# A change to a kernel

A Trainium2 kernel in raw Bass. Each change is traced through the code before it is run; then its result is given, and at the end why.

## The inputs

From the reference program:

~~~python
D_MODEL = 1024
BATCH = 1
SEQ = 512
DEPTH = 1
DEC_BATCH = 8
DEC_SEQ = 1
PAST_LEN = 1024
PAGE_SIZE = 128
LRU_WIDTH = D_MODEL // 2
LRU_BLOCKS = 8
LRU_BLOCK = LRU_WIDTH // LRU_BLOCKS
CONV_WIDTH = 4
LRU_C = 8.0
N_HEADS = 8
N_KV_HEADS = 2
HEAD_DIM = 64
Q_PER_KV = N_HEADS // N_KV_HEADS
ATTN_WIDTH = N_HEADS * HEAD_DIM
KV_WIDTH = N_KV_HEADS * HEAD_DIM
WINDOW = 128
BLOCK = 128
MIX_WIDTH = LRU_WIDTH + ATTN_WIDTH
IN_WIDTH = 2 * LRU_WIDTH + ATTN_WIDTH + 2 * KV_WIDTH
SPLITS = (LRU_WIDTH, 2 * LRU_WIDTH, 2 * LRU_WIDTH + ATTN_WIDTH, 2 * LRU_WIDTH + ATTN_WIDTH + KV_WIDTH)
N_GROUPS = 4
EXPERTS_PER_GROUP = 8
N_EXPERTS = N_GROUPS * EXPERTS_PER_GROUP
TOP_K = 2
D_EXPERT = D_MODEL // 4
DEEPNORM_ALPHA = (2.0 * DEPTH) ** 0.25
DEEPNORM_BETA = (8.0 * DEPTH) ** -0.25
LN_EPS = 1e-5
RMS_EPS = 1e-6
kernel_name = 'hymba_rglru_swa_sink_hier_moe_deepnorm_step'
~~~

The reference program's inputs, by name, type and shape:

~~~text
x_prompt: float32 [1, 512, 1024]
x_sample: float32 [8, 1, 1024]
c_prompt: float32 [1, 1024]
c_sample: float32 [8, 1024]
state_conv: float32 [1, 8, 3, 512]
state_h: float32 [1, 8, 512]
cache_k: float32 [1, 8, 128, 2, 64]
cache_v: float32 [1, 8, 128, 2, 64]
w_ada: float32 [1, 1024, 6144]
b_ada: float32 [1, 6144]
w_in: float32 [1, 1024, 1792]
conv_w: float32 [1, 4, 512]
conv_b: float32 [1, 512]
w_rg_a: float32 [1, 8, 64, 64]
b_rg_a: float32 [1, 8, 64]
w_rg_x: float32 [1, 8, 64, 64]
b_rg_x: float32 [1, 8, 64]
lru_lambda: float32 [1, 512]
sinks: float32 [1, 8]
g_lru: float32 [1, 512]
g_attn: float32 [1, 512]
w_out: float32 [1, 1024, 1024]
ln1_g: float32 [1, 1024]
ln1_b: float32 [1, 1024]
w_group: float32 [1, 1024, 4]
b_group: float32 [1, 4]
w_router: float32 [1, 4, 1024, 8]
b_router: float32 [1, 4, 8]
w_gate: float32 [1, 32, 1024, 256]
w_up: float32 [1, 32, 1024, 256]
w_down: float32 [1, 32, 256, 1024]
ln2_g: float32 [1, 1024]
ln2_b: float32 [1, 1024]
~~~

## The kernel

This version passes the check below. Parts that the changes do not touch are left out, as marked.

~~~python
import concourse.bass as bass
from concourse import mybir
from contextlib import ExitStack
F32 = mybir.dt.float32
BF16 = mybir.dt.bfloat16
I32 = mybir.dt.int32
U32 = mybir.dt.uint32
ALU = mybir.AluOpType
ACT = mybir.ActivationFunctionType
AX = mybir.AxisListType
P = 128
D = 1024
KD = D // P
T = 512
NS = 8
NT = T + NS
TT = T // P
HALF = 256
NC = NS + 1
# ... lines 20 to 27 left out
NG, EPG, NE = 4, 8, 32
DE = 256
NA, NB = EPG, (NE - EPG) // 2
NU = NA + NB
# ... lines 32 to 39 stand in the diff
LATER = LATER_A + LATER_B
ALPHA = 2.0 ** 0.25
LN_EPS = 1e-5
# ... lines 43 to 45 left out
NOWHERE = 1 << 20
# ... lines 47 to 50 left out
def build(nc, A, O):
    ctx = ExitStack()
    with ctx:
        base = (nc.sbuf_base + 63) // 64 * 64
# ... lines 55 to 62 left out
        def row(name, shape, region, off, dt=F32):
            return place(name, shape, at[region] + off, dt)
# ... lines 65 to 74 left out
        def late(name, shape, dt=F32):
            n = 4
            for d in shape[1:]:
                n *= d
            t = row(name, shape, "w", late_at[0], dt)
            late_at[0] += (n + 31) // 32 * 32
            assert late_at[0] <= size["w"]
            return t
        x_tok = row("x_tok", [P, TT + 1, D], "x", 0)
# ... lines 84 to 96 left out
        X = [row("X0", [P, D], "y", 0), row("X1", [P, D], "m", 16384)]
        ln2b = row("ln2b", [P, D], "y", 12288)
        XT = row("XT", [P, KD, P], "y", 8192)
        silu_g = row("silu_g", [P, DE], "w", 24576)
        z = row("z", [P, DE], "w", 25600)
        zT = row("zT", [P, 2, P], "w", 26624)
        yo = row("yo", [P, D], "y", 4096)
# ... lines 104 to 114 left out
        mod = row("mod", [P, 5, D], "m", 0)
        sq = row("sq", [P, FW, NT], "h", 0)
        smod = row("smod", [NS, 4, D], "h", 0)
# ... lines 118 to 142 left out
        rs = row("rs", [P, 264], "r", 96448)
        gb = row("gb", [P, D], "r", 67584)
        EXW = 2 * KD * DE + 2 * D
# ... lines 146 to 154 stand in the diff
        ones_bf = small("ones_bf", [P, P], BF16)
        ones = small("ones", [P, 32])
# ... lines 157 to 180 left out
        st2 = small("st2", [P, TT + 1, 4])
        eps2 = small("eps2", [P, 1])
        hot = small("hot", [P, TT + 1, NE], BF16)
        wt = small("wt", [P, TT + 1, 2])
# ... lines 185 to 190 left out
        uend = late("uend", [P, NU])
        uend_i = late("uend_i", [P, NU], I32)
# ... lines 193 to 195 left out
        sgrid = row("sgrid", [P, NSTEP], "y", 4608)
# ... lines 197 to 211 left out
        place_i = late("place_i", [P, 2, NSTEP], I32)
        arm_i = late("arm_i", [P, NSTEP], I32)
        before = late("before", [P, LATER_A, LATER_B])
# ... lines 215 to 226 stand in the diff
        step_hot = row("step_hot", [P, (TT + 1) * 2, NSTEP], "w", 13312)
        empty = row("empty", [P, NSTEP], "w", 15360)
        later_half = row("later_half", [P, NSTEP], "w", 15616)
# ... lines 230 to 242 stand in the diff
        y_dram = nc.dram_tensor("y_dram", (2 * NT, D), F32).ap()
        def sem(name):
            return ctx.enter_context(nc.semaphore(name))
        c_in, x_in, small_in, kv_in, brow_in, wrg_in = (sem(n) for n in ("c_in", "x_in", "small_in", "kv_in", "brow_in", "wrg_in"))
        ada_in = [sem(f"ada_in{i}") for i in range(4)]
        ada2_in = [sem(f"ada2_in{i}") for i in range(4)]
        win_in = [sem(f"win_in{i}") for i in range(3)]
        wout_in, mod_in, smod_in, lnp_in, wr_in = (sem(n) for n in ("wout_in", "mod_in", "smod_in", "lnp_in", "wr_in"))
        wA_in, wB_in = [sem(f"wA_in{i}") for i in range(ABUF)], [sem(f"wB_in{i}") for i in range(BBUF)]
        dA_in, dB_in = [sem(f"dA_in{i}") for i in range(ABUF)], [sem(f"dB_in{i}") for i in range(BBUF)]
        consts, kz_zero = sem("consts"), sem("kz_zero")
        csil_ready, cT_ps, cT_ready = sem("csil_ready"), sem("cT_ps"), sem("cT_ready")
        xT_ps, xT_v, xT_a, xs_ps = sem("xT_ps"), sem("xT_v"), sem("xT_a"), sem("xs_ps")
        small_ps, small_ready = sem("small_ps"), sem("small_ready")
        ada_used, m_ready, m_stored = sem("ada_used"), sem("m_ready"), sem("m_stored")
        mT_ps, mT_ready = sem("mT_ps"), sem("mT_ready")
# ... lines 259 to 273 left out
        yg_ready, L_ps, A_ps, L_ready, A_used = (sem(n) for n in (
            "yg_ready", "L_ps", "A_ps", "L_ready", "A_used"))
        var_ready, std_ready, norm_ready, xhat_ready, x1_ready, h2_ready = (sem(n) for n in (
            "var_ready", "std_ready", "norm_ready", "xhat_ready", "x1_ready", "h2_ready"))
        h2_stored, x1_stored = [sem("h2_stored0"), sem("h2_stored1")], sem("x1_stored")
        h2T_ps, h2T_v, h2T_a, lgT_ps, lgT_ready, lg_ps = (sem(n) for n in (
            "h2T_ps", "h2T_v", "h2T_a", "lgT_ps", "lgT_ready", "lg_ps"))
        top_ready, top_exp, hot_ready, rank_ps, rows_ready, slot_ready = (sem(n) for n in (
            "top_ready", "top_exp", "hot_ready", "rank_ps", "rows_ready", "slot_ready"))
        place_ps, idx_made, count_ps, steps_ready = (sem(n) for n in (
            "place_ps", "idx_made", "count_ps", "steps_ready"))
        idx_ready = sem("idx_ready")
        X_in = [sem(f"X_in{j}") for j in range(2)]
        XT_ps, XT_v, XT_a, gu_ps, silu_done, z_ready, zT_ps, zT_ready, y_ps, y_v, y_a = (sem(n) for n in (
# ... lines 288 to 299 stand in the diff
        MIX = [(i, t, P if t < TT else NS) for i, t in enumerate([*range(TT - 1), TT, TT - 1])]
        block = ctx.enter_context(nc.Block())
# ... lines 302 to 307 left out
        def _(sp):
            sp.dma_start(crow[0:NS, :], A["c_sample"][:, :]).then_inc(c_in, 16)
            sp.dma_start(crow[NS:NC, :], A["c_prompt"][:, :]).then_inc(c_in, 16)
            wa = A["w_ada"][0].rearrange("(p k) n -> p k n", k=KD)
            for j in range(KD):
                if j == 2:
                    sp.dma_start(x_tok[:, 0:TT, :], A["x_prompt"][0].rearrange("(t p) d -> p t d", p=P)).then_inc(x_in, 16)
# ... lines 315 to 359 left out
            for n, i in enumerate((2, 4, 3)):
                sp.dma_start(mod[:, n, :], m_dram[NS:NC, i, :].broadcast_to((P, D))).then_inc(mod_in, 16)
            sp.dma_start(mod[:, 3, :], A["ln1_g"].broadcast_to((P, D))).then_inc(mod_in, 16)
            sp.dma_start(mod[:, 4, :], A["ln1_b"].broadcast_to((P, D))).then_inc(mod_in, 16)
# ... lines 364 to 368 left out
            for n, i in enumerate((2, 4, 3)):
                sp.dma_start(smod[:, n, :], m_dram[0:NS, i, :]).then_inc(smod_in, 16)
            sp.wait_ge(O_stored, 2 * TT)
            sp.dma_start(wr[:, :, 0:NG], pair_rows(A["w_group"][0])).then_inc(wr_in, 16)
# ... lines 373 to 383 stand in the diff
            load_b(1, 0)
            sp.wait_ge(lg_ps, 1)
            sp.wait_ge(h2_stored[0], 16 * (TT // 2 + 1))
            sp.wait_ge(h2_stored[1], 16 * (TT // 2))
            load_b(1, 1)
# ... lines 389 to 394 stand in the diff
                    sp.dma_start(to[:, 0:KD * DE], g).then_inc(got, 16)
                    sp.dma_start(to[:, KD * DE:GU], u_).then_inc(got, 16)
# ... lines 397 to 403 left out
            for n in range(LATER):
# ... lines 405 to 416 left out
                for a in range(ABUF):
                    with sp.If(place == a):
                        sp.wait_ge(y_ps, free)
                        later_expert(e, wA[a], (False, True), dA_in[a])
                for b in range(BBUF):
                    with sp.If(place == ABUF + b):
# ... lines 423 to 445 stand in the diff
            def link(ins):
                steps[0] += 1
                ins.then_inc(pool_step, 1)
                pool.wait_ge(pool_step, steps[0])
            def step(ins):
                steps[0] += 1
                ins.then_inc(pool_step, 1)
# ... lines 453 to 466 left out
            pool.affine_select(out=ident[:, :], in_=ident[:, :], compare_op=ALU.not_equal, fill=1.0, base=0,
                               pattern=[[-1, P]], channel_multiplier=1).then_inc(consts, 1)
            step(pool.affine_select(out=mask[:, 0, :], in_=mask[:, 0, :], compare_op=ALU.is_ge, fill=NEG, base=0,
                                    pattern=[[1, P]], channel_multiplier=-1))
            step(pool.affine_select(out=mask[:, 1, :], in_=mask[:, 1, :], compare_op=ALU.is_ge, fill=NEG, base=0,
                                    pattern=[[-1, P]], channel_multiplier=1))
            step(pool.affine_select(out=tri[:, :], in_=tri[:, :], compare_op=ALU.is_gt, fill=0.0, base=0,
                                    pattern=[[1, P]], channel_multiplier=-1))
# ... lines 475 to 501 left out
            def late_bias_and_states():
# ... lines 503 to 508 left out
                rows_ = tails[:, :, :].rearrange("r f p -> r (f p)")
# ... lines 510 to 516 left out
                for n in range(2):
                    pool.dma_start(O[8 + n][0, :, WIN - 1].rearrange("b k d -> b (k d)"), knv[:, n, :]).then_inc(state_done, 16)
# ... lines 519 to 527 left out
            for rows_, n, got in ((mod, P, None), (smod, NS, smod_in)):
                if got is not None:
                    pool.wait_ge(got, 48)
                link(pool.tensor_tensor(gb[0:n, :], rows_[0:n, 1, :], mod[0:n, 4, :], ALU.mult))
                link(pool.tensor_tensor(rows_[0:n, 2, :], rows_[0:n, 2, :], gb[0:n, :], ALU.add))
# ... lines 533 to 539 stand in the diff
            link(pool.tensor_copy(sgrid[:, :], sgrid_i[:, :]))
            link(pool.iota(lanes_i[:, :], pattern=[[1, P]], base=0, channel_multiplier=0))
            link(pool.tensor_copy(lanes_f[:, :], lanes_i[:, :]))
# ... lines 543 to 548 stand in the diff
                pool.wait_ge(consts, 3)
                return values if len(values) > 1 else values[0]
            def first_gather(s):
                pool.indirect_dma_start(X[s][:, :], None, h_dram[:, :], bass.IndirectOffsetOnAxis(ap=idx_all[:, 0, s:s + 1], axis=0),
                                        bounds_check=NT - 1, oob_is_err=False).then_inc(X_in[s], 16)
            def gather(s, j, n):
                pool.tensor_copy(gidx[:, j:j + 1], idx_all[:, 0, bass.ds(s, 1)]).then_inc(idx_ready, 1)
                pool.wait_ge(idx_ready, counted(n + 1))
# ... lines 557 to 569 stand in the diff
                scatter(s)
            first_gather(0)
            first_gather(1)
            with pool.Fori(0, MINSTEP // 4) as i:
                for j in range(4):
# ... lines 575 to 586 stand in the diff
            pool.tensor_tensor(mark[:, :], mark[:, :], mark[:, :], ALU.add).then_inc(experts_done, 1)
        @block.scalar
        def _(act):
            steps = [0]
            def link(ins):
                steps[0] += 1
                ins.then_inc(act_step, 1)
                act.wait_ge(act_step, steps[0])
            act.wait_ge(c_in, 32)
            act.activation(csil[:, :], crow[:, :], ACT.Silu).then_inc(csil_ready, 1)
            act.dma_start(prm[0:16, :], A["conv_w"][0].rearrange("k (f p) -> (k f) p", p=P)).then_inc(small_in, 16)
# ... lines 598 to 723 left out
            def xhat(i, t, n):
# ... lines 725 to 727 left out
                act.activation(x_tok[0:n, t, :], u[0:n, i % 2, :], ACT.Identity, scale=st1[0:n, 2:3],
                               bias=st1[0:n, 3:4]).then_inc(xhat_ready, 1)
            def copy_h2T(i, t, n):
                act.wait_ge(h2T_ps, 2 * i + 2)
                act.activation(h2T[:, 4:8, t * P:t * P + n], B[5][:, :].rearrange("p (k m) -> p k m", m=P)[:, :, 0:n], ACT.Copy).then_inc(h2T_a, 1)
# ... lines 733 to 740 left out
            act.wait_ge(top_ready, 1)
            act.activation(gt[:, 1, :, :], gt[:, 0, :, :], ACT.Exp).then_inc(top_exp, 1)
# ... lines 743 to 752 stand in the diff
                act.activation(zT[:, :, :], B[4][:, 0:2 * P].rearrange("p (k m) -> p k m", m=P), ACT.Copy).then_inc(zT_ready, 1)
# ... lines 754 to 780 stand in the diff
            def link(ins):
                steps[0] += 1
                ins.then_inc(dve_step, 1)
                dve.wait_ge(dve_step, steps[0])
            def step(ins):
                steps[0] += 1
                ins.then_inc(dve_step, 1)
            def settle():
                dve.wait_ge(dve_step, steps[0])
            dve.wait_ge(cT_ps, 1)
            dve.wait_ge(consts, 3)
            dve.tensor_copy(cT[:, :, 0:NC], B[7][:, 0:KD * 16].rearrange("p (k c) -> p k c", c=16)[:, :, 0:NC]).then_inc(cT_ready, 1)
            for k in range(0, KD, 2):
                dve.wait_ge(xT_ps, k + 1)
                dve.tensor_copy(hT[:, k, 0:T], B[k % 4][:, :]).then_inc(xT_v, 1)
# ... lines 796 to 1126 left out
            link(dve.tensor_copy(rank_i[:, 0, :, :], rank[:, :, :]))
            step(dve.tensor_tensor(rank_i[:, 1, :, :], rank_i[:, 0, :, :], shift_i[:, :, :], ALU.arith_shift_right))
            link(dve.scalar_tensor_tensor(out=base_of[:, :, :], in0=rank[:, :, :], scalar=float(LANE), in1=base_of[:, :, :],
# ... lines 1130 to 1136 stand in the diff
                return v.rearrange("p t (c a) -> p (t c) a", a=1).broadcast_to((P, (TT + 1) * 2, n))
            step(dve.tensor_tensor(step_hot[:, :, :], sgrid[:, :].rearrange("p (a s) -> p a s", a=1).broadcast_to((P, (TT + 1) * 2, NSTEP)),
                                   pairs(step_i[:, :, :], NSTEP), ALU.is_equal))
# ... lines 1140 to 1142 left out
            dve.tensor_tensor(step_hot[:, :, :], step_hot[:, :, :], pairs(pair_id[:, :, :], NSTEP), ALU.mult).then_inc(slot_ready, 1)
# ... lines 1144 to 1148 left out
            dve.wait_ge(place_ps, 1)
            step(dve.tensor_scalar(empty[:, :], B[3][:, 0:NSTEP], 0.5, float(NOWHERE), ALU.is_lt, ALU.mult))
            step(dve.tensor_scalar(later_half[:, :], B[3][:, 0:NSTEP], NT + 0.5, float(-NT), ALU.is_gt, ALU.mult))
# ... lines 1152 to 1157 stand in the diff
                                   start_a.rearrange("p (i j) -> p i j", j=1).broadcast_to((P, LATER_A, LATER_B)), ALU.is_lt))
            step(dve.tensor_reduce(loads[:, 0, 0:LATER_A], before[:, :, :], AX.X, ALU.add))
            link(dve.tensor_reduce(loads[:, 0, LATER_A:LATER], before[:, :, :].rearrange("p i j -> p j i"), AX.X, ALU.add))
# ... lines 1161 to 1183 left out
            link(dve.tensor_scalar(place_i[:, :, :], unit_i[:, :, :], 1, None, ALU.bitwise_and))
            step(dve.scalar_tensor_tensor(out=arm_i[:, :], in0=place_i[:, 0, :], scalar=float(BBUF), in1=place_i[:, 1, :],
# ... lines 1186 to 1199 stand in the diff
            def copy_XT(n):
# ... lines 1201 to 1254 stand in the diff
            pe.wait_ge(csil_ready, 1)
            for k in range(KD):
                last = pe.transpose(B[7][:, 16 * k:16 * k + NC], csil[:, k::KD], ident[0:NC, 0:NC])
            last.then_inc(cT_ps, 1)
            def modulation(chunks):
                for j in chunks:
# ... lines 1261 to 1267 left out
                    else:
                        pe.wait_ge(ada_in[j] if j < 4 else yy_in[j - 4], 16)
# ... lines 1270 to 1534 left out
            pe.wait_ge(slot_ready, 1)
            for t, n in TILES:
                for c in range(2):
# ... lines 1538 to 1543 stand in the diff
                last.then_inc(XT_ps, 1)
            def lanes(a, b):
                return [wA[a], wA[a], wB[b][:, 0, :], wB[b][:, 1, :]]
            def one(n):
                arm = pe.value_load(arm_i[0:1, bass.ds(n, 1)], min_val=0, max_val=ABUF * BBUF - 1)
                need_a = pe.value_load(wneed[0:1, 0, bass.ds(n, 1)], min_val=32, max_val=16 * NA + 16)
                need_b = pe.value_load(wneed[0:1, 1, bass.ds(n, 1)], min_val=64, max_val=32 * NB)
                for a in range(ABUF):
                    for b in range(BBUF):
                        with pe.If(arm == BBUF * a + b):
                            pe.wait_ge(XT_v, n + 1)
                            pe.wait_ge(XT_a, n + 1)
                            pe.wait_ge(wA_in[a], need_a)
                            pe.wait_ge(wB_in[b], need_b)
                            for k in range(KD):
                                for g, w in enumerate(lanes(a, b)):
                                    gu = w[:, 0:GU].rearrange("p (c k f) -> p c k f", c=2, k=KD)
                                    last = pe.matmul(B[2][32 * g:32 * g + 32, :], XT[:, k, 32 * g:32 * g + 32],
                                                     gu[:, :, k, :], start=(k == 0), stop=(k == KD - 1))
                            last.then_inc(gu_ps, 1)
                parity = pe.value_load(odd[0:1, :, :].rearrange("p a b -> p (a b)")[:, bass.ds(n, 1)], min_val=0, max_val=1)
                for p in range(2):
                    with pe.If(parity == 1 - p):
                        pe.wait_ge(X_in[p], 8 * n + (24 if p == 0 else 16))
                        transpose_X(p, 0)
                        pe.wait_ge(z_ready, n + 1)
                        for k in range(2):
                            last = pe.transpose(B[4][:, k * P:(k + 1) * P], z[:, k::2], ident[:, :])
                        last.then_inc(zT_ps, 1)
                        transpose_X(p, 1)
                for a in range(ABUF):
# ... lines 1575 to 1582 stand in the diff
                                for c in range(2):
                                    dn = GU + k * D + c * 512
                                    for g, w in enumerate(lanes(a, b)):
                                        last = pe.matmul(B[5 + c][32 * g:32 * g + 32, :], zT[:, k, 32 * g:32 * g + 32],
                                                         w[:, dn:dn + 512], start=(k == 0), stop=(k == 1))
                            last.then_inc(y_ps, 1)
            pe.wait_ge(steps_ready, 1)
            pe.wait_ge(X_in[0], 16)
# ... lines 1591 to 1611 stand in the diff
        "ln2_g", "ln2_b"]
_OUTS = [(1, T, D), (NS, 1, D), (1, 1, CW - 1, W), (1, 1, W), (1, 1, WIN, NKV, HD), (1, 1, WIN, NKV, HD),
         (1, NS, CW - 1, W), (1, NS, W), (1, NS, WIN, NKV, HD), (1, NS, WIN, NKV, HD)]
def kernel(**inputs):
# ... lines 1616 to 1619 left out
    arrays, A, O = {}, {}, []
    for name in _INS:
        a = np.ascontiguousarray(inputs[name])
        arrays[f"in_{name}"] = a
        A[name] = nc.dram_tensor(f"in_{name}", a.shape, mybir.dt.from_np(a.dtype), kind="ExternalInput").ap()
    for i, shape in enumerate(_OUTS):
        O.append(nc.dram_tensor(f"out_{i}", shape, F32, kind="ExternalOutput").ap())
# ... lines 1627 to 1629 left out
~~~

## The check

Each version is built for the chip and then run in the instruction-level simulator with its race detector on. The run must end, and the outputs must be finite and agree with the reference within bounds. A version can fail by a data race, a semaphore race, a deadlock, NaN or inf, wrong values, a read of memory that it has not written, or a refusal by the build. The simulator fills memory that was never written with NaN and refuses most reads of bytes that still belong to an earlier tile.

## Change 1, to the kernel above

~~~diff
--- before.py
+++ after.py
@@ -32,8 +32,10 @@
 WA, WB = 64, 32
 MAXSTEP = max((2 * NT + (WA - 1) * NA) // WA, (2 * NT + (WB - 1) * NB) // WB)
 MINSTEP = max(NA, NB)
-NSTEP = MAXSTEP + 2
+NSTEP = (MAXSTEP + 2 + 15) // 16 * 16
 LANE = 64
+SD = NS * D // P
+PS = P // NS
 assert NSTEP <= LANE
 ABUF, BBUF = 2, 2
 LATER_A, LATER_B = NA - ABUF, NB - BBUF
@@ -146,9 +148,27 @@
         GU = 2 * KD * DE
         wA = [row("wA0", [P, EXW], "r", 0), row("wA1", [P, EXW], "r", 4 * EXW)]
         wB = [row("wB0", [P, 2, EXW], "x", 0), row("wB1", [P, 2, EXW], "r", 8 * EXW)]
-        yy = row("yy", [P, TT + 1, 2, D], "r", 0)
-        wdiag = row("wdiag", [P, TT + 1, 2, P], "r", 65536)
-        yout = row("yout", [P, 2, D], "w", 0)
+        yy = [row(f"yy{t}", [P, 2, D], "r", 8192 * t) for t in range(TT - 1)] + [row(f"yy{TT - 1}", [P, 2, D], "h", 0)]
+        yout = row("yout", [P, TT, D], "r", 24576)
+        spare = row("spare", [P, D], "r", 40960)
+        scaled_ = row("scaled_", [P, 2, D], "r", 49152)
+        gate_row = row("gate_row", [P, D], "w", 0)
+        ysam = row("ysam", [P, D], "w", 4096)
+        wl = row("wl", [P, NSTEP], "w", 16896)
+        tok_hot = row("tok_hot", [P, T], "w", 17408)
+        per_row = row("per_row", [P, P], "w", 19456)
+        aident = row("aident", [P, P], "w", 19968)
+        sam = row("sam", [P, 4, SD], "w", 20480)
+        ys = row("ys", [P, 2, SD], "w", 21504)
+        sf = row("sf", [P, 2, SD], "w", 22016)
+        ssum = row("ssum", [P, 8], "w", 22528)
+        w_now = row("w_now", [P, 1], "w", 22560)
+        last_step_f = row("last_step_f", [P, 1], "w", 22592)
+        tok_last = row("tok_last", [P, TT], "w", 22624)
+        of_last = row("of_last", [P, NSTEP], "w", 22656)
+        is_last = row("is_last", [P, NSTEP], "w", 22848)
+        no_sample = row("no_sample", [P, NSTEP], "w", 23040)
+        no_prompt = row("no_prompt", [P, NSTEP], "w", 23232)
         ident = small("ident", [P, P])
         mask = small("mask", [P, 2, P])
         tri = small("tri", [P, P], BF16)
@@ -215,12 +235,12 @@
         turn_of = late("turn_of", [P, LATER])
         loads = late("loads", [P, 2, LATER])
         loads_i = late("loads_i", [P, 4, LATER], I32)
-        sorted_ = row("sorted_", [P, LATER, LATER], "y", 8800)
+        sorted_ = row("sorted_", [P, LATER, LATER], "y", 8960)
         wneed = late("wneed", [P, 2, NSTEP], I32)
         steps_i = late("steps_i", [P, 1], I32)
         steps_f = late("steps_f", [P, 1])
         ends_i = late("ends_i", [P, 2, 3], I32)
-        idx_all = late("idx_all", [P, 2, NSTEP], I32)
+        idx_all = late("idx_all", [P, 3, NSTEP], I32)
         lane_i = late("lane_i", [P, TT + 1, 2], I32)
         step_i = late("step_i", [P, TT + 1, 2], I32)
         lane_hot = row("lane_hot", [P, (TT + 1) * 2, P], "w", 8192)
@@ -230,13 +250,14 @@
         lanes_i = row("lanes_i", [P, P], "w", 15872, I32)
         lanes_f = row("lanes_f", [P, P], "w", 16384)
         gidx = late("gidx", [P, 2], I32)
-        sidx = late("sidx", [P, 1], I32)
+        sidx = late("sidx", [P, 2], I32)
         mark = small("mark", [P, 1])
         code_a = small("code_a", [P, (LATER_A + ABUF - 1) // ABUF * ABUF], I32)
         odd = small("odd", [P, (NSTEP + 1) // 2, 2], I32)
         code_b = small("code_b", [P, LATER_B], I32)
         code = small("code", [P, LATER])
-        B = [ctx.enter_context(nc.psum_tensor(f"B{i}", [P, 512], F32)) for i in range(8)]
+        PB = [ctx.enter_context(nc.psum_tensor(f"PB{i}", [P, 2, 512], F32)) for i in range(4)]
+        B = [PB[i // 2][:, i % 2, :] for i in range(8)]
         m_dram = nc.dram_tensor("m_dram", (NC, 6, D), F32).ap()
         h_dram = nc.dram_tensor("h_dram", (NT, D), F32).ap()
         x1_dram = nc.dram_tensor("x1_dram", (NT, D), F32).ap()
@@ -288,12 +309,13 @@
             "XT_ps", "XT_v", "XT_a", "gu_ps", "silu_done", "z_ready", "zT_ps", "zT_ready", "y_ps", "y_v", "y_a"))
         y_out = sem("y_out")
         experts_done, yy_in, out_ready, out_done = sem("experts_done"), [sem(f"yy_in{i}") for i in range(TT + 1)], sem("out_ready"), [sem("out_done0"), sem("out_done1")]
-        wdiag_ready, ysum_ps, gated = (sem(n) for n in ("wdiag_ready", "ysum_ps", "gated"))
+        ysum_ps = sem("ysum_ps")
         state_done, cache_done = sem("state_done"), sem("cache_done")
         dve_step, act_step, pool_step = sem("dve_step"), sem("act_step"), sem("pool_step")
         ORDER = [0, 8, 1, 9, 2, 10, 3, 11, 12, 13, 4, 5, 6, 7]
         WCH = [0, 4, 1, 5, 6, 2, 3]
         GELU_AT, K_AT = 10, 8
+        PAIR = [1, 0, 2, 3]
         LAST = [max(q for q in range(len(ORDER)) if ORDER[q] // 2 == c) for c in WCH]
         HALVES = [(0, HALF), (HALF, NT - HALF)]
         TILES = [(t, P) for t in range(TT)] + [(TT, NS)]
@@ -373,11 +395,19 @@
             for g in range(NG):
                 sp.dma_start(wr[:, :, NG + g * EPG:NG + (g + 1) * EPG], pair_rows(A["w_router"][0, g])).then_inc(wr_in, 16)
             for i, t, n in MIX:
+                if i == TT:
+                    sp.wait_ge(rows_ready, 3)
+                    for c in range(2):
+                        for b in range(TT):
+                            sp.dma_start(y_dram[c * NT + b * P:c * NT + (b + 1) * P, :], X[0][:, :]).then_inc(x1_stored, 16)
                 sp.wait_ge(h2_ready, i + 1)
                 sp.dma_start(h_dram[t * P:t * P + n, :], h2[0:n, i % 2, :]).then_inc(h2_stored[i % 2], 16)
                 sp.wait_ge(x1_ready, i + 1)
                 sp.dma_start(x1_dram[t * P:t * P + n, :], x_tok[0:n, t, :]).then_inc(x1_stored, 16)
-            sp.wait_ge(x1_stored, 16 * (TT + 1))
+            sp.wait_ge(L_ps, TT + 1)
+            sp.wait_ge(A_ps, TT)
+            sp.dma_start(gate_row[:, :], m_dram[NS:NC, 5, :].broadcast_to((P, D))).then_inc(smod_in, 16)
+            sp.wait_ge(x1_stored, 16 * (3 * TT + 1))
             load_b(0, 0)
             load_b(0, 1)
             sp.wait_ge(lgT_ps, 2)
@@ -389,6 +419,12 @@
             sp.wait_ge(steps_ready, 1)
             sp.dma_start(mod[:, 3, :], A["ln2_g"].broadcast_to((P, D))).then_inc(lnp_in, 16)
             sp.dma_start(ln2b[:, :], A["ln2_b"].broadcast_to((P, D))).then_inc(lnp_in, 16)
+            sp.dma_start(sam[:, 0, :], x1_dram[T:NT, :].rearrange("r (q d) -> (r q) d", d=SD)).then_inc(lnp_in, 16)
+            for r in range(NS):
+                sp.dma_start(sam[PS * r:PS * (r + 1), 1, :], m_dram[r, 5, :].rearrange("(q d) -> q d", d=SD)).then_inc(lnp_in, 16)
+            for n, a in ((2, "ln2_g"), (3, "ln2_b")):
+                for r in range(NS):
+                    sp.dma_start(sam[PS * r:PS * (r + 1), n, :], A[a][0].rearrange("(q d) -> q d", d=SD)).then_inc(lnp_in, 16)
             def later_expert(e, to, parts, got):
                 g, u_, d = (w[bass.ds(e, 1)].rearrange("a p k f -> p (a k f)") for w in (wg_d, wu_d, wd_d))
                 if parts[0]:
@@ -423,23 +459,25 @@
                         sp.wait_ge(y_ps, free)
                         for q in range(2):
                             later_expert(e + q, wB[b][:, q, :], (False, True), dB_in[b])
-            last_step = sp.value_load(uend_i[0:1, NU - 2:NU - 1], min_val=1, max_val=MAXSTEP)
-            sp.wait_ge(y_ps, last_step)
-            sp.dma_start(mod[:, 0, :], m_dram[NS:NC, 5, :].broadcast_to((P, D))).then_inc(lnp_in, 16)
-            sp.dma_start(smod[:, 3, :], m_dram[0:NS, 5, :]).then_inc(lnp_in, 16)
-            sp.dma_start(x_tok[:, 0:TT, :], x1_dram[0:T, :].rearrange("(t p) d -> p t d", p=P)).then_inc(lnp_in, 16)
-            sp.dma_start(x_tok[0:NS, TT, :], x1_dram[T:NT, :]).then_inc(lnp_in, 16)
+            nsteps = sp.value_load(steps_i[0:1, 0:1], min_val=MINSTEP, max_val=MAXSTEP)
+            for unit in (NA - 2, NU - 2):
+                last_step = sp.value_load(uend_i[0:1, unit:unit + 1], min_val=1, max_val=MAXSTEP)
+                sp.wait_ge(y_ps, last_step)
+            sp.dma_start(x_tok[:, 0:TT, :], x1_dram[0:T, :].rearrange("(t p) d -> p t d", p=P)).then_inc(yy_in[TT], 16)
+            sp.wait_ge(y_out, 32 * nsteps - 32)
+            for t in range(TT):
+                sp.dma_start(yy[t][:, :, :], y_dram.rearrange("(c n) d -> n c d", c=2)[t * P:(t + 1) * P, :, :]).then_inc(yy_in[t], 16)
             sp.wait_ge(experts_done, 1)
-            for t, n in TILES:
-                for c in range(2):
-                    sp.dma_start(yy[0:n, t, c, :], y_dram[c * NT + t * P:c * NT + t * P + n, :]).then_inc(yy_in[t], 16)
+            for c in range(2):
+                sp.dma_start(ys[:, c, :], y_dram[c * NT + T:c * NT + NT, :].rearrange("r (q d) -> (r q) d", d=SD)).then_inc(lnp_in, 16)
             yp = O[0][0].rearrange("(t p) d -> t p d", p=P)
-            for t, n in TILES:
+            for t in range(TT):
                 sp.wait_ge(out_ready, t + 1)
-                dst = yp[t] if t < TT else O[1].rearrange("b s d -> (b s) d")
-                sp.dma_start(dst, yout[0:n, t % 2, :]).then_inc(out_done[t % 2], 16)
-            sp.wait_ge(out_done[0], 16 * (TT // 2 + 1))
-            sp.wait_ge(out_done[1], 16 * (TT // 2))
+                sp.dma_start(yp[t], yout[:, t, :]).then_inc(out_done[0], 16)
+            sp.wait_ge(out_ready, TT + 1)
+            sp.dma_start(O[1].rearrange("b s (q d) -> (b s q) d", d=SD), sf[:, 0, :]).then_inc(out_done[1], 16)
+            sp.wait_ge(out_done[0], 16 * TT)
+            sp.wait_ge(out_done[1], 16)
         @block.gpsimd
         def _(pool):
             steps = [0]
@@ -533,7 +571,12 @@
                 pool.tensor_tensor(rows_[0:n, 1, :], rows_[0:n, 1, :], mod[0:n, 3, :], ALU.mult).then_inc(rows_ready, 1)
             pool.wait_ge(L_ps, TT + 1)
             pool.wait_ge(A_ps, TT)
-            step(pool.memset(X[0][:, :], 0.0))
+            pool.memset(X[0][:, :], 0.0).then_inc(rows_ready, 1)
+            link(pool.memset(per_row[:, :], 1.0 / D))
+            link(pool.affine_select(out=per_row[:, :], in_=per_row[:, :], compare_op=ALU.is_ge, fill=0.0, base=0,
+                                    pattern=[[-PS, NS], [0, PS]], channel_multiplier=1))
+            link(pool.affine_select(out=per_row[:, :], in_=per_row[:, :], compare_op=ALU.is_ge, fill=0.0, base=PS - 1,
+                                    pattern=[[PS, NS], [0, PS]], channel_multiplier=-1))
             pool.wait_ge(x1_ready, TT + 1)
             step(pool.memset(X[1][:, :], 0.0))
             link(pool.iota(sgrid_i[:, :], pattern=[[1, NSTEP]], base=0, channel_multiplier=0))
@@ -543,6 +586,7 @@
             pool.memset(mark[:, :], 0.0).then_inc(rows_ready, 1)
             pool.wait_ge(h2_stored[0], 16 * (TT // 2 + 1))
             pool.wait_ge(h2_stored[1], 16 * (TT // 2))
+            pool.wait_ge(x1_stored, 16 * (3 * TT + 1))
             pool.wait_ge(idx_made, 1)
             def counted(*values):
                 values = [v if isinstance(v, int) else pool.to_reg(v) for v in values]
@@ -557,13 +601,14 @@
                 pool.indirect_dma_start(X[j][:, :], None, h_dram[:, :], bass.IndirectOffsetOnAxis(ap=gidx[:, j:j + 1], axis=0),
                                         bounds_check=NT - 1, oob_is_err=False).then_inc(X_in[j], 16)
             def scatter(s):
-                outputs = counted(s + 2)
+                outputs = counted(2 * s + 3)
                 pool.wait_ge(y_v, outputs)
                 pool.wait_ge(y_a, outputs)
-                pool.tensor_copy(sidx[:, :], idx_all[:, 1, bass.ds(s, 1)]).then_inc(idx_ready, 1)
+                pool.tensor_copy(sidx[:, :], idx_all[:, 1:3, bass.ds(s, 1)].rearrange("p c s -> p (c s)")).then_inc(idx_ready, 1)
                 pool.wait_ge(idx_ready, counted(2 * s + 2))
-                pool.indirect_dma_start(y_dram[:, :], bass.IndirectOffsetOnAxis(ap=sidx[:, :], axis=0),
-                                        yo[:, :], None, bounds_check=2 * NT - 1, oob_is_err=False).then_inc(y_out, 16)
+                for c, rows_ in enumerate((yo, ysam)):
+                    pool.indirect_dma_start(y_dram[:, :], bass.IndirectOffsetOnAxis(ap=sidx[:, c:c + 1], axis=0),
+                                            rows_[:, :], None, bounds_check=2 * NT - 1, oob_is_err=False).then_inc(y_out, 16)
             def one(s, j):
                 pool.wait_ge(XT_ps, counted(2 * s + 2))
                 gather(s + 2, j, 2 * s)
@@ -575,12 +620,17 @@
                     one(4 * i + j, j % 2)
             pool.wait_ge(steps_ready, 1)
             nsteps = pool.value_load(steps_i[0:1, 0:1], min_val=MINSTEP, max_val=MAXSTEP)
-            with pool.Fori(MINSTEP // 4, MAXSTEP // 4) as i:
+            def quad(i):
                 with pool.If(nsteps > 4 * i):
                     for j in range(4):
                         with pool.If(nsteps > 4 * i + j):
                             one(4 * i + j, j % 2)
-            ends = [pool.value_load(ends_i[0:1, 0, j:j + 1], min_val=16, max_val=16 * (MAXSTEP + 1)) for j in range(3)]
+            with pool.Fori(MINSTEP // 4, MINSTEP // 4 + 1) as i:
+                quad(i)
+            with pool.If(nsteps > MINSTEP + 4):
+                with pool.Fori(MINSTEP // 4 + 1, MAXSTEP // 4) as i:
+                    quad(i)
+            ends = [pool.value_load(ends_i[0:1, 0, j:j + 1], min_val=16, max_val=32 * (MAXSTEP + 1)) for j in range(3)]
             pool.wait_ge(y_out, ends[0])
             pool.wait_ge(X_in[0], ends[1])
             pool.wait_ge(X_in[1], ends[2])
@@ -743,10 +793,12 @@
             act.wait_ge(top_ready, 2)
             act.activation(col[:, 5, :], col[:, 4, :], ACT.Exp).then_inc(top_exp, 1)
             act.activation(st1[:, 1:2], st1[:, 0:1], ACT.Copy).then_inc(y_a, 1)
+            act.wait_ge(idx_made, 2)
             def copy_XT(n):
                 act.wait_ge(XT_ps, 2 * n + 2)
                 act.activation(XT[:, 4:8, :], B[1][:, :].rearrange("p (k m) -> p k m", m=P), ACT.Copy).then_inc(XT_a, 1)
             def one(n, first):
+                act.activation(w_now[:, :], wl[:, bass.ds(n, 1)], ACT.Copy).then_inc(silu_done, 1)
                 act.wait_ge(gu_ps, n + 1)
                 act.activation(silu_g[:, :], B[2][:, 0:DE], ACT.Silu).then_inc(silu_done, 1)
                 act.wait_ge(zT_ps, n + 1)
@@ -754,27 +806,36 @@
                 copy_XT(n + 1)
                 act.wait_ge(y_ps, n + 1)
                 if not first:
-                    act.wait_ge(y_out, 16 * n)
-                act.activation(yo[:, 512:D], B[6][:, :], ACT.Copy).then_inc(y_a, 1)
+                    act.wait_ge(y_out, 32 * n)
+                act.activation(ysam[:, 512:D], B[6][:, :], ACT.Copy).then_inc(y_a, 1)
+                act.wait_ge(y_v, 2 * n + 2)
+                act.activation(ysam[:, 0:512], B[5][:, :], ACT.Copy).then_inc(y_a, 1)
             copy_XT(0)
             one(0, True)
             with act.Fori(1, MINSTEP) as n:
                 one(n, False)
             nsteps = act.value_load(steps_i[0:1, 0:1], min_val=MINSTEP, max_val=MAXSTEP)
-            with act.Fori(MINSTEP // 4, MAXSTEP // 4) as i:
+            def quad(i):
                 with act.If(nsteps > 4 * i):
                     for j in range(4):
                         with act.If(nsteps > 4 * i + j):
                             one(4 * i + j, False)
-            def row_stats(t, n):
-                f, spare = yy[0:n, t, 0, :], yy[0:n, t, 1, :]
-                act.wait_ge(var_ready, TT + 2 + t)
-                link(act.activation(spare, f, ACT.Copy, accum_out=st2[0:n, t, 0:1]))
-                link(act.activation(st2[0:n, t, 1:2], st2[0:n, t, 0:1], ACT.Copy, scale=-1.0 / D))
-                link(act.activation(spare, f, ACT.Square, bias=st2[0:n, t, 1:2], accum_out=st2[0:n, t, 0:1]))
-                act.activation(st2[0:n, t, 2:3], st2[0:n, t, 0:1], ACT.Sqrt, scale=1.0 / D, bias=eps2[0:n, :]).then_inc(std_ready, 1)
-            for t, n in TILES:
-                row_stats(t, n)
+            with act.Fori(MINSTEP // 4, MINSTEP // 4 + 1) as i:
+                quad(i)
+            with act.If(nsteps > MINSTEP + 4):
+                with act.Fori(MINSTEP // 4 + 1, MAXSTEP // 4) as i:
+                    quad(i)
+            act.wait_ge(steps_ready, 1)
+            link(act.activation(ssum[:, 7:8], eps2[:, :], ACT.Sqrt))
+            for t in range(TT):
+                act.wait_ge(ysum_ps, t + 1)
+                total = PB[PAIR[t]][:, :, :].rearrange("p c d -> p (c d)")
+                link(act.activation(spare[:, :], total, ACT.Copy, accum_out=st2[:, t, 0:1]))
+                link(act.activation(st2[:, t, 1:2], st2[:, t, 0:1], ACT.Copy, scale=-1.0 / D))
+                link(act.activation(spare[:, :], total, ACT.Square, bias=st2[:, t, 1:2], accum_out=st2[:, t, 0:1]))
+                act.activation(st2[:, t, 2:3], st2[:, t, 0:1], ACT.Sqrt, scale=1.0 / D, bias=eps2[:, :]).then_inc(std_ready, 1)
+            act.wait_ge(ysum_ps, TT + 2)
+            act.activation(ssum[:, 3:4], B[2][:, 8:9], ACT.Sqrt, bias=eps2[:, :]).then_inc(std_ready, 1)
         @block.vector
         def _(dve):
             steps = [0]
@@ -1130,7 +1191,7 @@
                                           op0=ALU.mult, op1=ALU.add))
             link(dve.tensor_tensor(wide[:, :, :], rank_i[:, 1, :, :], wide[:, :, :], ALU.mult))
             link(dve.tensor_tensor(slot[:, :, :], wide[:, :, :], base_of[:, :, :], ALU.add))
-            dve.wait_ge(rows_ready, 3)
+            dve.wait_ge(rows_ready, 4)
             step(dve.tensor_scalar(lane_i[:, :, :], slot[:, :, :], 6, None, ALU.arith_shift_right))
             link(dve.tensor_scalar(step_i[:, :, :], slot[:, :, :], LANE - 1, None, ALU.bitwise_and))
             def pairs(v, n):
@@ -1152,6 +1213,30 @@
             settle()
             link(dve.scalar_tensor_tensor(out=idx_all[:, 1, :], in0=B[3][:, 0:NSTEP], scalar=1.0, in1=empty[:, :], op0=ALU.subtract, op1=ALU.add))
             dve.tensor_tensor(idx_all[:, 0, :], idx_all[:, 1, :], later_half[:, :], ALU.add).then_inc(idx_made, 1)
+            step(dve.tensor_tensor(step_hot[:, :, :], sgrid[:, :].rearrange("p (a s) -> p a s", a=1).broadcast_to((P, (TT + 1) * 2, NSTEP)),
+                                   pairs(step_i[:, :, :], NSTEP), ALU.is_equal))
+            settle()
+            dve.tensor_tensor(step_hot[:, :, :], step_hot[:, :, :], pairs(wt[:, :, :], NSTEP), ALU.mult).then_inc(slot_ready, 1)
+            link(dve.tensor_tensor(steps_f[:, :], uend[:, NA - 1:NA], uend[:, NU - 1:NU], ALU.max))
+            link(dve.tensor_scalar(last_step_f[:, :], steps_f[:, :], -1.0, None, ALU.add))
+            step(dve.tensor_scalar(is_last[:, :], sgrid[:, :], last_step_f[:, 0:1], float(NOWHERE), ALU.is_equal, ALU.mult))
+            step(dve.scalar_tensor_tensor(out=of_last[:, :], in0=sgrid[:, :], scalar=last_step_f[:, 0:1], in1=idx_all[:, 0, :],
+                                          op0=ALU.is_equal, op1=ALU.mult))
+            step(dve.tensor_scalar(no_sample[:, :], idx_all[:, 0, :], T - 0.5, float(NOWHERE), ALU.is_gt, ALU.mult))
+            step(dve.tensor_scalar(no_prompt[:, :], idx_all[:, 0, :], T - 0.5, float(NOWHERE), ALU.is_lt, ALU.mult))
+            settle()
+            step(dve.tensor_tensor(idx_all[:, 2, :], idx_all[:, 1, :], no_prompt[:, :], ALU.add))
+            link(dve.tensor_tensor(no_sample[:, :], no_sample[:, :], is_last[:, :], ALU.add))
+            step(dve.tensor_tensor(idx_all[:, 1, :], idx_all[:, 1, :], no_sample[:, :], ALU.add))
+            link(dve.tensor_reduce(tok_last[:, 0:1], of_last[:, :], AX.X, ALU.add))
+            for b in range(1, TT):
+                step(dve.tensor_scalar(tok_last[:, b:b + 1], tok_last[:, 0:1], float(-b * P), None, ALU.add))
+            settle()
+            for b in range(TT):
+                step(dve.tensor_scalar(tok_hot[:, b * P:(b + 1) * P], lanes_f[:, :], tok_last[:, b:b + 1], None, ALU.is_equal))
+            step(dve.tensor_scalar(aident[:, :], ident[:, :], ALPHA, None, ALU.mult))
+            dve.wait_ge(place_ps, 2)
+            dve.tensor_copy(wl[:, :], B[3][:, 64:64 + NSTEP]).then_inc(idx_made, 1)
             step(dve.tensor_copy(uend_i[:, :], uend[:, :]))
             start_a, start_b = uend[:, ABUF - 1:NA - 1], uend[:, NA + BBUF - 1:NU - 1]
             link(dve.tensor_tensor(before[:, :, :], start_b.rearrange("p (i j) -> p i j", i=1).broadcast_to((P, LATER_A, LATER_B)),
@@ -1186,14 +1271,15 @@
                                           op0=ALU.mult, op1=ALU.add))
             step(dve.tensor_scalar(wneed[:, 0, :], round_i[:, 0, :], 32.0, 32.0, ALU.mult, ALU.add))
             step(dve.tensor_scalar(wneed[:, 1, :], round_i[:, 1, :], 64.0, 64.0, ALU.mult, ALU.add))
-            link(dve.tensor_tensor(steps_f[:, :], uend[:, NA - 1:NA], uend[:, NU - 1:NU], ALU.max))
             step(dve.tensor_copy(steps_i[:, :], steps_f[:, :]))
-            step(dve.tensor_scalar(ends_i[:, 1, 0:1], steps_f[:, :], 2.0, None, ALU.mult))
+            step(dve.tensor_scalar(ends_i[:, 1, 0:1], steps_f[:, :], 4.0, None, ALU.mult))
             step(dve.tensor_scalar(ends_i[:, 1, 1:2], steps_f[:, :], 3.0, None, ALU.add))
             link(dve.tensor_scalar(ends_i[:, 1, 2:3], steps_f[:, :], 2.0, None, ALU.add))
             link(dve.tensor_scalar(ends_i[:, 1, :], ends_i[:, 1, :], 1, None, ALU.arith_shift_right))
             step(dve.tensor_scalar(ends_i[:, 0, :], ends_i[:, 1, :], 16.0, None, ALU.mult))
             step(dve.memset(mark[:, :], 0.0))
+            step(dve.memset(eps2[:, :], LN_EPS))
+            settle()
             dve.memset(st1[:, 2:3], 0.0).then_inc(steps_ready, 1)
             dve.memset(st1[:, 3:4], 0.0).then_inc(y_v, 1)
             dve.wait_ge(steps_ready, 1)
@@ -1201,54 +1287,68 @@
                 dve.wait_ge(XT_ps, 2 * n + 1)
                 dve.tensor_copy(XT[:, 0:4, :], B[0][:, :].rearrange("p (k m) -> p k m", m=P)).then_inc(XT_v, 1)
             def one(n, first):
-                dve.wait_ge(silu_done, n + 1)
                 if not first:
                     dve.wait_ge(zT_ps, n)
-                dve.tensor_tensor(z[:, :], silu_g[:, :], B[2][:, DE:2 * DE], ALU.mult).then_inc(z_ready, 1)
+                dve.wait_ge(silu_done, 2 * n + 2)
+                dve.scalar_tensor_tensor(out=z[:, :], in0=silu_g[:, :], scalar=w_now[:, 0:1], in1=B[2][:, DE:2 * DE],
+                                         op0=ALU.mult, op1=ALU.mult).then_inc(z_ready, 1)
                 copy_XT(n + 1)
                 dve.wait_ge(y_ps, n + 1)
                 if not first:
-                    dve.wait_ge(y_out, 16 * n)
-                dve.tensor_copy(yo[:, 0:512], B[5][:, :]).then_inc(y_v, 1)
+                    dve.wait_ge(y_out, 32 * n)
+                dve.tensor_tensor(yo[:, 0:512], B[5][:, :], gate_row[:, 0:512], ALU.mult).then_inc(y_v, 1)
+                dve.wait_ge(y_a, 2 * n + 2)
+                dve.tensor_tensor(yo[:, 512:D], B[6][:, :], gate_row[:, 512:D], ALU.mult).then_inc(y_v, 1)
+            dve.wait_ge(smod_in, 64)
             copy_XT(0)
             one(0, True)
             with dve.Fori(1, MINSTEP) as n:
                 one(n, False)
             nsteps = dve.value_load(steps_i[0:1, 0:1], min_val=MINSTEP, max_val=MAXSTEP)
-            with dve.Fori(MINSTEP // 4, MAXSTEP // 4) as i:
+            def quad(i):
                 with dve.If(nsteps > 4 * i):
                     for j in range(4):
                         with dve.If(nsteps > 4 * i + j):
                             one(4 * i + j, False)
-            for t, n in TILES:
-                for c in range(2):
-                    dve.tensor_scalar(wdiag[0:n, t, c, 0:n], ident[0:n, 0:n], wt[0:n, t, c:c + 1], None, ALU.mult).then_inc(wdiag_ready, 1)
-            step(dve.memset(eps2[:, :], LN_EPS))
-            dve.wait_ge(lnp_in, 96)
-            def gated_sum(t, n):
-                f = yy[0:n, t, 0, :]
-                for c in range(2):
-                    dve.wait_ge(ysum_ps, 2 * t + c + 1)
-                    gate = mod[:, 0, c * 512:(c + 1) * 512] if t < TT else smod[0:NS, 3, c * 512:(c + 1) * 512]
-                    dve.tensor_tensor(f[:, c * 512:(c + 1) * 512], B[2 * (t % 2) + c][0:n, :], gate, ALU.mult).then_inc(gated, 1)
-                dve.wait_ge(gated, 2 * (t + 1))
-                settle()
-                dve.scalar_tensor_tensor(out=f, in0=x_tok[0:n, t, :], scalar=ALPHA, in1=f, op0=ALU.mult, op1=ALU.add).then_inc(var_ready, 1)
-            def scaled(t, n):
-                f = yy[0:n, t, 0, :]
+            with dve.Fori(MINSTEP // 4, MINSTEP // 4 + 1) as i:
+                quad(i)
+            with dve.If(nsteps > MINSTEP + 4):
+                with dve.Fori(MINSTEP // 4 + 1, MAXSTEP // 4) as i:
+                    quad(i)
+            dve.wait_ge(lnp_in, 16 * (3 + 3 * NS))
+            def normalised(t):
+                total = PB[PAIR[t]][:, :, :].rearrange("p c d -> p (c d)")
+                f = scaled_[:, t % 2, :]
                 dve.wait_ge(std_ready, TT + 2 + t)
-                link(dve.reciprocal(st2[0:n, t, 3:4], st2[0:n, t, 2:3]))
-                link(dve.scalar_tensor_tensor(out=f, in0=f, scalar=st2[0:n, t, 1:2], in1=mod[0:n, 3, :],
-                                              op0=ALU.add, op1=ALU.mult))
-                if t >= 2:
-                    dve.wait_ge(out_done[t % 2], 16 * (t // 2))
-                dve.scalar_tensor_tensor(out=yout[0:n, t % 2, :], in0=f, scalar=st2[0:n, t, 3:4], in1=ln2b[0:n, :],
+                link(dve.reciprocal(st2[:, t, 3:4], st2[:, t, 2:3]))
+                link(dve.scalar_tensor_tensor(out=f, in0=total, scalar=st2[:, t, 1:2], in1=mod[:, 3, :], op0=ALU.add, op1=ALU.mult))
+                dve.scalar_tensor_tensor(out=yout[:, t, :], in0=f, scalar=st2[:, t, 3:4], in1=ln2b[:, :],
                                          op0=ALU.mult, op1=ALU.add).then_inc(out_ready, 1)
-            for t, n in TILES:
-                gated_sum(t, n)
-                if t:
-                    scaled(*TILES[t - 1])
-            scaled(*TILES[TT])
+            def sample_sum():
+                dve.wait_ge(lnp_in, 16 * (5 + 3 * NS))
+                link(dve.tensor_tensor(sf[:, 0, :], ys[:, 0, :], ys[:, 1, :], ALU.add))
+                link(dve.tensor_tensor(sf[:, 0, :], sf[:, 0, :], sam[:, 1, :], ALU.mult))
+                link(dve.scalar_tensor_tensor(out=sf[:, 0, :], in0=sam[:, 0, :], scalar=ALPHA, in1=sf[:, 0, :], op0=ALU.mult, op1=ALU.add))
+                dve.tensor_reduce(ssum[:, 0:1], sf[:, 0, :], AX.X, ALU.add).then_inc(var_ready, 1)
+            def sample_squares():
+                dve.wait_ge(ysum_ps, TT + 1)
+                link(dve.tensor_copy(ssum[:, 1:2], B[2][:, 0:1]))
+                link(dve.tensor_scalar(sf[:, 0, :], sf[:, 0, :], ssum[:, 1:2], None, ALU.subtract))
+                link(dve.tensor_tensor(sf[:, 1, :], sf[:, 0, :], sf[:, 0, :], ALU.mult))
+                dve.tensor_reduce(ssum[:, 2:3], sf[:, 1, :], AX.X, ALU.add).then_inc(var_ready, 1)
+            def sample_normalised():
+                dve.wait_ge(std_ready, TT + 2 + TT)
+                link(dve.reciprocal(ssum[:, 4:5], ssum[:, 3:4]))
+                link(dve.scalar_tensor_tensor(out=sf[:, 0, :], in0=sf[:, 0, :], scalar=ssum[:, 4:5], in1=sam[:, 2, :],
+                                              op0=ALU.mult, op1=ALU.mult))
+                dve.tensor_tensor(sf[:, 0, :], sf[:, 0, :], sam[:, 3, :], ALU.add).then_inc(out_ready, 1)
+            normalised(0)
+            normalised(1)
+            sample_sum()
+            normalised(2)
+            sample_squares()
+            normalised(3)
+            sample_normalised()
         @block.tensor
         def _(pe):
             pe.wait_ge(consts, 2)
@@ -1538,6 +1638,12 @@
                     last = pe.matmul(B[3][:, 0:NSTEP], lane_hot[0:n, 2 * t + c, :], step_hot[0:n, 2 * t + c, :],
                                      start=(t + c == 0), stop=(t + c == TT + 1))
             last.then_inc(place_ps, 1)
+            pe.wait_ge(slot_ready, 2)
+            for t, n in TILES:
+                for c in range(2):
+                    last = pe.matmul(B[3][:, 64:64 + NSTEP], lane_hot[0:n, 2 * t + c, :], step_hot[0:n, 2 * t + c, :],
+                                     start=(t + c == 0), stop=(t + c == TT + 1))
+            last.then_inc(place_ps, 1)
             def transpose_X(p, half):
                 for k in range(4 * half, 4 * half + 4):
                     last = pe.transpose(B[half][:, (k % 4) * P:(k % 4 + 1) * P], X[p][:, k::KD], ident[:, :])
@@ -1575,8 +1681,8 @@
                     for b in range(BBUF):
                         with pe.If(arm == BBUF * a + b):
                             pe.wait_ge(zT_ready, n + 1)
-                            pe.wait_ge(y_v, n + 1)
-                            pe.wait_ge(y_a, n + 1)
+                            pe.wait_ge(y_v, 2 * n + 1)
+                            pe.wait_ge(y_a, 2 * n + 1)
                             pe.wait_ge(dA_in[a], need_a)
                             pe.wait_ge(dB_in[b], need_b)
                             for k in range(2):
@@ -1591,21 +1697,37 @@
             transpose_X(0, 0)
             transpose_X(0, 1)
             nsteps = pe.value_load(steps_i[0:1, 0:1], min_val=MINSTEP, max_val=MAXSTEP)
-            with pe.Fori(0, MAXSTEP // 4) as i:
-                with pe.If(nsteps > 4 * i):
-                    with pe.Fori(0, 4) as j:
-                        with pe.If(nsteps > 4 * i + j):
-                            one(4 * i + j)
-            pe.wait_ge(wdiag_ready, 2 * (TT + 1))
-            for t, n in TILES:
-                pe.wait_ge(yy_in[t], 48 if t < 4 else 32)
-                if t >= 2:
-                    pe.wait_ge(gated, 2 * (t - 1))
+            with pe.Fori(0, (MAXSTEP + 15) // 16) as o:
+                with pe.If(nsteps > 16 * o):
+                    with pe.Fori(0, 4) as i:
+                        with pe.If(nsteps > 16 * o + 4 * i):
+                            with pe.Fori(0, 4) as j:
+                                with pe.If(nsteps > 16 * o + 4 * i + j):
+                                    one(16 * o + 4 * i + j)
+            def add_up(t):
+                bank = PB[PAIR[t]]
+                pe.wait_ge(yy_in[t], 16)
                 for c in range(2):
+                    half = slice(c * 512, (c + 1) * 512)
+                    pe.matmul(bank[:, c, :], aident[:, :], x_tok[:, t, half], start=True, stop=False)
                     for e in range(2):
-                        last = pe.matmul(B[2 * (t % 2) + c][0:n, :], wdiag[0:n, t, e, 0:n], yy[0:n, t, e, c * 512:(c + 1) * 512],
-                                         start=(e == 0), stop=(e == 1))
-                    last.then_inc(ysum_ps, 1)
+                        pe.matmul(bank[:, c, :], ident[:, :], yy[t][:, e, half], start=False, stop=False)
+            def add_last(t):
+                for c in range(2):
+                    last = pe.matmul(PB[PAIR[t]][:, c, :], tok_hot[:, t * P:(t + 1) * P], yo[:, c * 512:(c + 1) * 512], start=False, stop=True)
+                last.then_inc(ysum_ps, 1)
+            pe.wait_ge(yy_in[TT], 16)
+            add_up(0)
+            pe.wait_ge(y_v, 2 * nsteps + 1)
+            pe.wait_ge(y_a, 2 * nsteps + 1)
+            add_last(0)
+            for t in range(1, TT):
+                add_up(t)
+                add_last(t)
+            pe.wait_ge(out_ready, 1)
+            for j in range(2):
+                pe.wait_ge(var_ready, TT + 2 + j)
+                pe.matmul(B[2][:, 8 * j:8 * j + 1], per_row[:, :], ssum[:, 2 * j:2 * j + 1], start=True, stop=True).then_inc(ysum_ps, 1)
 _INS = ["x_prompt", "x_sample", "c_prompt", "c_sample", "state_conv", "state_h", "cache_k", "cache_v", "w_ada", "b_ada",
         "w_in", "conv_w", "conv_b", "w_rg_a", "b_rg_a", "w_rg_x", "b_rg_x", "lru_lambda", "sinks", "g_lru", "g_attn",
         "w_out", "ln1_g", "ln1_b", "w_group", "b_group", "w_router", "b_router", "w_gate", "w_up", "w_down",
~~~

### Trace

1. The diff in order.
 - Constants: `NSTEP` rises, `SD` and `PS` are new.
 - Layout: `yy` is split into four tiles (three in "r", one in "h"). `spare`, `scaled_`, `gate_row`, `ysam` and many "w" rows are new; `wdiag` goes; `yout` and `sorted_` move.
 - `idx_all` gets 3 planes and `sidx` two columns. PSUM becomes four `PB` pairs with `B` as views.
 - Semaphores: `wdiag_ready` and `gated` go.
 - SP: zero-fill of `y_dram`, the `gate_row` load, `sam` loads on `lnp_in`, a new order of tail loads on `yy_in`, new stores.
 - Pool: `rows_ready` gains one, `per_row`, two scatters a step, a split loop.
 - ACT: `w_now`, `ysam`, statistics from PSUM.
 - DVE: `wl`, `tok_hot`, `aident`, the weighted `z`, gated `yo`, a new tail.
 - PE: a second placement matmul, nested loops, `add_up`, `add_last`, two tiny matmuls.

2. Numbers. `MAXSTEP` = max(1544//64, 1412//32) = max(24, 44) = 44, `MINSTEP` = 12, `NSTEP` = 61//16*16 = 48 (was 46). `SD` = 64, `PS` = 16. In "w": `step_hot` 13312 + 10·48·4 = 15232, below `empty` at 15360; `lanes_f` ends at 16896 where `wl` starts; `tok_hot` 17408–19456, `per_row` to 19968, `aident` to 20480, `sam` to 21504, `no_prompt` to 23424, below `silu_g` at 24576. No printed rows collide.

3. Zero-fill of `y_dram`: is `X[0]` written first and left alone? `pool.memset(X[0][:, :], 0.0).then_inc(rows_ready, 1)` is the third increment after the two of the `mod`/`smod` loop, and SP waits for 3. Eight stores and five x1 stores give 13·16 = 208 = 16·(3·4+1), which both SP and Pool await before `first_gather(0)` overwrites `X[0]`. The mark memset becomes the fourth, and DVE now waits for 4. Closed.

4. Does `smod_in` mix increments? The Pool waits for 48 before it can raise `rows_ready` to 3, and `gate_row` is issued after SP has passed that wait, so the fourth increment of 16 comes after the wait for 48. DVE then waits for 64, the full total. Ordered.

5. Second placement. DVE rewrites `step_hot` after `place_ps` 1, so the first matmuls have read it. PE writes `B[3][:, 64:112]` after `slot_ready` 2, which DVE raises after its reads of `B[3][:, 0:48]`; DVE writes `wl` after `place_ps` 2. The Trainium skill's PSUM page says two engines on one bank and quadrant collide; here these accesses alternate by semaphore. ACT reads `wl` after `idx_made` 2. No fault.

6. Step loop, n = 0: `y_v` and `y_a` start at 1. PE wants 1 each. ACT copies `B[6]` while DVE reads `B[5]`, raising both to 2; ACT waits `y_v` ≥ 2 and DVE `y_a` ≥ 2 before they swap banks, reaching 3; `scatter(0)` wants 3. For n = 5, PE wants 11 and the scatter 13 = 1 + 2·6. Last trip n = nsteps−1: scatter wants 2·nsteps+1, the value PE awaits before `add_last(0)`. Two scatters give 32 on `y_out`, and writers wait `32 * n`. `silu_done` is two per step, DVE waits `2n+2`. `w_now` is rewritten only after `y_ps` of the previous step, hence after its `z`. `ends_i`: (4·steps)>>1 times 16 = 32·steps. All counts agree.

7. Last step. Prompt rows get `NOWHERE` in `idx_all[:, 1]` through `is_last`, so the zero rows stay and `tok_hot` adds `yo` on PE. `of_last` takes the lane's token; empty and sample lanes match no column in 0–511. `y_out` ≥ 32·nsteps−32 cannot be filled by the last scatters, since those are issued only after `y_v` of the last step, which waited for that same value. Values hold.

8. Tail buffers. `yy0`–`yy2` take bytes 0–24576 of "r", which is `wA0`; `x_tok` lies in `wB0`. SP waits `y_ps` for units NA−2 and NU−2, the last users of those slots. `yout`, `spare` and `scaled_` lie in `wA1` and `wB1`, written after `ysum_ps`, which follows all expert matmuls on PE. Closed.

9. Who tells PE that `yy[t]` has arrived? SP: `sp.dma_start(yy[t][:, :, :], ...).then_inc(yy_in[t], 16)`, one DMA per tile. PE: `pe.wait_ge(yy_in[t], 16)`. The same semaphores have an earlier user, untouched by the diff: `pe.wait_ge(ada_in[j] if j < 4 else yy_in[j - 4], 16)`. The removed wait was `pe.wait_ge(yy_in[t], 48 if t < 4 else 32)`. Two loads per tile gave 32, so tiles 0 to 3 had 16 standing from the modulation weights and tile 4 had none. That resolves the 48: for t = 0..3 the value is already 16 long before the experts begin, and one load now takes it to 32.

10. So the wait for 16 in `add_up(t)` passes at once for all four prompt tiles. Does another wait order the read? Before `add_up(0)` comes `pe.wait_ge(yy_in[TT], 16)`, a truly fresh semaphore, but it covers only `x_tok`, issued before the `yy` loads; SP waits on `y_out` between them. The later waits on `y_v` and `y_a` concern DVE and ACT, not these DMAs. `out_ready` comes after. Nothing orders `pe.matmul(bank[:, c, :], ident[:, :], yy[t][:, e, half], ...)` behind the DMA that writes `yy[t]`. The Trainium skill's DMA page says only the full completion increment means the data has landed. The read of `yy[0]` meets the DMA's write on every schedule as an unordered pair.

11. A second place: DVE waits `lnp_in` ≥ 432 (27 loads), while two `ys` loads add 32 after `experts_done`. No semaphore places DVE's wait before those issues; whether anything places the first 27 completions before them is not traced here, so different increments might formally meet it. This comes later, since `ys` follows the last scatter.

12. Forecast: loop, placement and layout hold up on the printed lines. The stale count on `yy_in[0..3]` leaves PE reading `yy` while SP's loads write it, present on every schedule; the possible `lnp_in` ambiguity ranks second. An unordered DMA write against a matmul read should be reported first, with wrong sums behind it.

Verdict before the run: it fails with a data race (chance of passing: 4 in 100).

### Result

The version failed with a data race.

~~~text
RaceCondition: Single-core race (core 0)
READ(yy0_119) without proper synchronization with prior op WRITE(yy0_119) that updates yy_in0 to 32, but this READ only waited on yy_in0 >= 16. The prior op is SDMA packets on HWDGE queue of SP (qSPDynamicHW) engines 0,1,2,3,4,5,6,7,8,9,10,11,12,13,14,15 (#195 on engine 0).
Prior Instruction I-2679 :  SP DMACopy wait:S[y_out]>=R[SP_tmp_2676] out=[dt.float32@yy0_119_set:[[2048, 128], [1024, 2], [1, 1024]]] in=[dt.float32@y_dram_set:[[1024, 128], [532480, 2], [1, 1024]]] queue=qSPDynamicHW mode=Copy oob_is_err=True cce_op=AluOpType.bypass single_packet=False ant_dge_precooked=True  update:S[yy_in0]+=16
Current Instruction I-6463 :  PE Matmult out=[dt.float32@PB1_set:[[1024, 128], [1, 512]]] in=[dt.float32@yy0_119_set:[[2048, 128], [1, 512]], dt.float32@ident_143_set:[[128, 128], [1, 128]]] start_tensor_calc=False stop_tensor_calc=False tile_size=(128, 128) tile_position=(0, 0) 
~~~

## Why change 1 failed

Another version passed the same check. Against the failing version:

~~~diff
--- before.py
+++ after.py
@@ -168,6 +168,7 @@
         of_last = row("of_last", [P, NSTEP], "w", 22656)
         is_last = row("is_last", [P, NSTEP], "w", 22848)
         no_sample = row("no_sample", [P, NSTEP], "w", 23040)
+        earlier_i = row("earlier_i", [P, 1], "w", 23424, I32)
         no_prompt = row("no_prompt", [P, NSTEP], "w", 23232)
         ident = small("ident", [P, P])
         mask = small("mask", [P, 2, P])
@@ -459,12 +460,12 @@
                         sp.wait_ge(y_ps, free)
                         for q in range(2):
                             later_expert(e + q, wB[b][:, q, :], (False, True), dB_in[b])
-            nsteps = sp.value_load(steps_i[0:1, 0:1], min_val=MINSTEP, max_val=MAXSTEP)
-            for unit in (NA - 2, NU - 2):
-                last_step = sp.value_load(uend_i[0:1, unit:unit + 1], min_val=1, max_val=MAXSTEP)
-                sp.wait_ge(y_ps, last_step)
+            earlier_out = sp.value_load(earlier_i[0:1, 0:1], min_val=32 * (MINSTEP - 1), max_val=32 * MAXSTEP)
+            ends_a, ends_b = [sp.value_load(uend_i[0:1, unit:unit + 1], min_val=1, max_val=MAXSTEP) for unit in (NA - 2, NU - 2)]
+            sp.wait_ge(y_ps, ends_a)
+            sp.wait_ge(y_ps, ends_b)
             sp.dma_start(x_tok[:, 0:TT, :], x1_dram[0:T, :].rearrange("(t p) d -> p t d", p=P)).then_inc(yy_in[TT], 16)
-            sp.wait_ge(y_out, 32 * nsteps - 32)
+            sp.wait_ge(y_out, earlier_out)
             for t in range(TT):
                 sp.dma_start(yy[t][:, :, :], y_dram.rearrange("(c n) d -> n c d", c=2)[t * P:(t + 1) * P, :, :]).then_inc(yy_in[t], 16)
             sp.wait_ge(experts_done, 1)
@@ -1219,6 +1220,7 @@
             dve.tensor_tensor(step_hot[:, :, :], step_hot[:, :, :], pairs(wt[:, :, :], NSTEP), ALU.mult).then_inc(slot_ready, 1)
             link(dve.tensor_tensor(steps_f[:, :], uend[:, NA - 1:NA], uend[:, NU - 1:NU], ALU.max))
             link(dve.tensor_scalar(last_step_f[:, :], steps_f[:, :], -1.0, None, ALU.add))
+            step(dve.tensor_scalar(earlier_i[:, :], last_step_f[:, :], 32.0, None, ALU.mult))
             step(dve.tensor_scalar(is_last[:, :], sgrid[:, :], last_step_f[:, 0:1], float(NOWHERE), ALU.is_equal, ALU.mult))
             step(dve.scalar_tensor_tensor(out=of_last[:, :], in0=sgrid[:, :], scalar=last_step_f[:, 0:1], in1=idx_all[:, 0, :],
                                           op0=ALU.is_equal, op1=ALU.mult))
@@ -1706,7 +1708,7 @@
                                     one(16 * o + 4 * i + j)
             def add_up(t):
                 bank = PB[PAIR[t]]
-                pe.wait_ge(yy_in[t], 16)
+                pe.wait_ge(yy_in[t], 32)
                 for c in range(2):
                     half = slice(c * 512, (c + 1) * 512)
                     pe.matmul(bank[:, c, :], aident[:, :], x_tok[:, t, half], start=True, stop=False)
~~~

`yy_in[0]` to `yy_in[3]` are reused semaphores. PE's earlier `pe.wait_ge(ada_in[j] if j < 4 else yy_in[j - 4], 16)` waits for 16 on them; a wait takes nothing off the count, and no printed line clears it. The removed tail wait, `48 if t < 4 else 32`, allowed for it: 16 standing plus two loads of 16. The change issues one load per tile, `sp.dma_start(yy[t][:, :, :], ...).then_inc(yy_in[t], 16)`, so its completion takes the count to 32. That is what the message says: the write "updates yy_in0 to 32".

PE's `pe.wait_ge(yy_in[t], 16)` is met by the old 16. The preceding wait on `yy_in[TT]` covers only `x_tok`. So the `ident` matmul into `PB1` (tile 0, `PAIR[0]` = 1) reads `yy0` with nothing ordering it after the DMA, I-2679 against I-6463.

The rule is the DMA skill page's: only the full completion increment means the data has landed. The message applies it. `pe.wait_ge(yy_in[t], 32)` cures the fault by demanding this load's own increment. Nothing in the code would hold the matmul back on a chip either: it could add stale or half-written rows.

The trace in hindsight. Steps 9 and 10 decided it: the 16 already standing on `yy_in[0..3]`, the single new load to 32, and the wait of 16. The message confirms both values and the tile.

The `MAXSTEP`, `NSTEP`, `x1_stored`, `y_v`, `y_out` and `lnp_in` sums recount correctly.

Step 9 inferred the earlier loads' increments from the old 48, as their issue lines are left out; the message settles it for `yy_in[0]`, and the passing run, whose wait of 32 is met for every tile, bears it out for the other three. Step 8's last users of the slots rest on left-out placement lines.

Step 11's doubt was not borne out: the passing version's 432 and 464 waits on `lnp_in` are untouched and were not reported. That settles nothing about a chip.

To carry over. When a change alters how many DMAs increment a semaphore that earlier work also used, recompute the wait as the count already standing plus the new increments; here 16 + 16, not 16.
